# A change to a kernel

A Trainium2 kernel in Tile for eight cores. Each change is traced through the code before it is run; then its result is given, and at the end why.

## The inputs

From the reference program:

~~~python
D_MODEL = 1024
BATCH = 1
SEQ = 1024
DEPTH = 1
HEAD_DIM = 64
NSA_HEADS = 8
NSA_KV_HEADS = 2
SWA_HEADS = 8
SWA_KV_HEADS = 2
CMP_BLOCK = 32
CMP_STRIDE = 16
CMP_HIDDEN = 256
SLC_BLOCK = 64
N_SELECT = 16
NSA_WINDOW = 512
SWA_WINDOW = 128
Q_BLOCK = 128
RMS_EPS = 1e-6
NEG = -1e30
BIG = 1e30
NSA_WIDTH = NSA_HEADS * HEAD_DIM
SWA_WIDTH = SWA_HEADS * HEAD_DIM
KV_NSA = NSA_KV_HEADS * HEAD_DIM
KV_SWA = SWA_KV_HEADS * HEAD_DIM
SPLIT_SIZES = (NSA_WIDTH, 2 * KV_NSA, 2 * KV_NSA, 2 * KV_NSA, 3 * NSA_HEADS, NSA_WIDTH,
               SWA_WIDTH, 2 * KV_SWA, SWA_WIDTH, 2 * D_MODEL)
D_IN = sum(SPLIT_SIZES)
kernel_name = 'hybrid_nsa_swa_sink_gated_block'
_drawn_inputs = setup_float32
def setup_float32(seed: int = 0) -> dict:
    key = jax.random.key(0)
    ks = jax.random.split(key, 20)
    D, L, dh = D_MODEL, DEPTH, HEAD_DIM
    nrm = lambda k, shape, fan: jax.random.normal(k, shape, jnp.float32) * (fan ** -0.5)
    return {
        'x': jax.random.normal(ks[0], (BATCH, SEQ, D), jnp.float32),
        'c': jax.random.normal(ks[1], (BATCH, D), jnp.float32),
        'w_ada': nrm(ks[2], (L, D, 3 * D), D) * 0.5,
        'b_ada': 0.01 * jax.random.normal(ks[3], (L, 3 * D), jnp.float32),
        'g_pre': 1.0 + 0.05 * jax.random.normal(ks[4], (L, D), jnp.float32),
        'g_post': 1.0 + 0.05 * jax.random.normal(ks[5], (L, D), jnp.float32),
        'w_in': nrm(ks[6], (L, D, D_IN), D),
        'pe_cmp_k': 0.02 * jax.random.normal(ks[7], (L, CMP_BLOCK, dh), jnp.float32),
        'pe_cmp_v': 0.02 * jax.random.normal(ks[8], (L, CMP_BLOCK, dh), jnp.float32),
        'w_cmp_k1': nrm(ks[9], (L, CMP_BLOCK * dh, CMP_HIDDEN), CMP_BLOCK * dh),
        'w_cmp_k2': nrm(ks[10], (L, CMP_HIDDEN, dh), CMP_HIDDEN),
        'w_cmp_v1': nrm(ks[11], (L, CMP_BLOCK * dh, CMP_HIDDEN), CMP_BLOCK * dh),
        'w_cmp_v2': nrm(ks[12], (L, CMP_HIDDEN, dh), CMP_HIDDEN),
        'w_o_nsa': nrm(ks[13], (L, NSA_WIDTH, D), NSA_WIDTH),
        'w_o_swa': nrm(ks[14], (L, SWA_WIDTH, D), SWA_WIDTH),
        'w_out': nrm(ks[15], (L, D, D), D),
        'sinks': jax.random.normal(ks[16], (L, SWA_HEADS), jnp.float32),
    }
def setup_float32(seed=0):
    import zlib
    import numpy as np
    out = dict(_drawn_inputs(seed))
    spreads = {}
    factors = {'b_ada': 4.259, 'pe_cmp_k': 64.0, 'pe_cmp_v': 8.0}
    for name, (base, spread) in spreads.items():
        noise = np.random.default_rng([zlib.crc32(name.encode()), seed]).standard_normal(out[name].shape)
        drawn = base * np.exp(spread * noise) if base else spread * noise
        out[name] = __import__('jax').numpy.asarray(drawn.astype(out[name].dtype))
    for name, factor in factors.items():
        out[name] = (out[name] * factor).astype(out[name].dtype)
    return out
def setup_inputs():
    return {k: jnp.asarray(v).astype(jnp.bfloat16) for k, v in setup_float32(0).items()}
~~~

## The kernel

This version passes the check below. Parts that the changes do not touch are left out, as marked.

~~~python
import functools
import ml_dtypes
import numpy as np
import concourse.bass as bass
from concourse import mybir
from concourse.kernels.custom_comms.operand import DstId
from concourse.libnrt import get_dma_mask_from_physical, logical_to_physical_core_id
BF = mybir.dt.bfloat16
F32 = mybir.dt.float32
ACT = mybir.ActivationFunctionType
ALU = mybir.AluOpType
AX = mybir.AxisListType
N = 8
S = 1024
D = 1024
P = 128
DH = 64
NCB = 63
NEG = -1e30
EPS = 1e-6
KA = 100
SINK = 64
# ... lines 23 to 40 left out
    c1 = np.concatenate([ident, 32.0 * ident, ones, diag_s, far_s, cm_s], 1)
# ... lines 42 to 55 left out
        for kind, row in ((1, 0), (2, 1), (3, 3)):
# ... lines 57 to 69 left out
def _phys(node, logical):
    return logical_to_physical_core_id(logical, node, trn_type="TRN2")
def _chip(arm):
    r = arm.logical % N
    base = arm.logical - r
    return r, [_phys(arm.node_id_4, base + t) for t in range(N)], int(arm) % 128
def _masks(me, cores, per):
    order = sorted(range(len(cores)), key=lambda t: bin(get_dma_mask_from_physical(me, cores[t])).count("1"))
    taken, out = 0, [0] * len(cores)
    for t in order:
        free = get_dma_mask_from_physical(me, cores[t]) & ~taken
        mine = [e for e in range(16) if free >> e & 1][:per]
        assert len(mine) == per
        out[t] = sum(1 << e for e in mine)
        taken |= out[t]
    return out
def kernel(tc, ins, outs):
# ... lines 87 to 90 left out
    c1_d = nc.inline_tensor(c1_np, name="tab_c1")
    cmt_d = nc.inline_tensor(cmt_np, name="tab_cmt")
    aug_d = nc.inline_tensor(_aug_tables(), name="tab_aug")
    ET = mybir.EngineType
    with tc.sbuf_pool(name="sb", bufs=1) as sb, tc.sbuf_pool(name="wk", bufs=2) as wk, tc.psum_pool(
        name="ps", bufs=6
    ) as psA, tc.psum_pool(name="pso", bufs=2) as psO:
        def T(name, shape, dt=BF):
            return sb.tile(shape, dt, name=name)
        def bank():
            return psA.tile([P, 512], F32, name="bank", tag="bank")
        def tileO():
            return psO.tile([P, 512], F32, name="op", tag="op")
        xn_mine = T("xn_mine", [P, 4, 8, P])
        xn_all = T("xn_all", [P, 8, 8, P])
        mod_mine = T("mod_mine", [P, 2], F32)
        mod_all = T("mod_all", [P, 8, 2], F32)
        gate_mine = T("gate_mine", [P, 1], F32)
        gate_all = T("gate_all", [P, 8, 1], F32)
        kraw = T("kraw", [P, S])
        ka = {b: T("ka_" + b, [P, S]) for b in ("s", "w", "b")}
        va = {b: T("va_" + b, [P, 8, 65]) for b in ("s", "w", "b")}
        hid_mine = T("hid_mine", [64, 128])
        hid = T("hid", [P, 2, 128])
        rec_a = T("rec_a", [P, 4, P])
        rec_b = T("rec_b", [P, 4, P])
        rec_o = T("rec_o", [P, 8, D])
        shared = [xn_all[:], mod_all[:], gate_all[:], kraw[:], hid[:], rec_a[:], rec_b[:], rec_o[:]]
        shared += [ka[b][0:64, :] for b in ka] + [va[b][:] for b in va]
        def block_of(r):
            return (r % 2) * 4 + r // 2
        with tc.collective(replica_groups=[list(range(N))], shared_outs=shared, sems=11) as cc, tc.manual_schedule(
            engines={ET.SP, ET.PE}
        ):
            e0, e1, eg, e2, e5, e3 = cc.sems[:6]
            e4 = cc.sems[6:10]
            loc = cc.sems[10]
            def transfer(arm, phys, mask, sem, pieces):
                to = DstId(rid=arm.pa.rid, pnc=phys % N)
                return bass.RemoteDMATransfer(
                    dma_engine_mask=mask,
                    pieces=[
                        ([src], [bass.Dst(dst, rid=to.rid, pnc=to.pnc, write_sem=sem.sem)]) for src, dst in pieces
                    ],
                )
            def exchange(build, local=None):
                for arm in tc.SwitchCoreId([ET.Pool], n=512):
                    r, cores, me = _chip(arm)
                    tr = build(arm, r, cores, me)
                    if tr:
                        cc.remote_dma_fused(tr, local_sem=local)
# ... lines 142 to 170 left out
            wv = w_in[0].rearrange("(k p) c -> p k c", p=P)
            def wload(c0, n, col):
                nc.sync.dma_start(out=w_sb[:, :, c0 : c0 + n], in_=wv[:, :, bass.ds(col, n)])
            br = pid % 4
# ... lines 175 to 193 left out
            def norm(i):
                xt = x_h[:, i, :]
                ss = wk.tile([P, 1], F32, name="ss", bufs=4)
                if i % 2 == 0:
                    junk = wk.tile([P, D], BF, name="junk", bufs=1)
                    nc.scalar.activation(out=junk[:], in_=xt, func=ACT.Square, accum_out=ss[:])
                else:
                    junk2 = wk.tile([P, D], BF, name="junk2", bufs=1)
                    nc.vector.scalar_tensor_tensor(
                        out=junk2[:], in0=xt, scalar=1.0, in1=xt, op0=ALU.mult, op1=ALU.mult, accum_out=ss[:]
                    )
                rs = wk.tile([P, 1], F32, name="rs", bufs=4)
                nc.scalar.activation(out=rs[:], in_=ss[:], func=ACT.Sqrt, bias=epsd[:, 0:1])
                nc.vector.reciprocal(out=rs[:], in_=rs[:])
                dg = wk.tile([P, P], BF, name="dg", bufs=4)
                nc.vector.tensor_scalar(out=dg[:], in0=ident32, scalar1=rs[:], scalar2=None, op0=ALU.mult)
                for h in range(2):
                    tp = bank()
                    for k in range(4):
                        kk = 4 * h + k
                        nc.tensor.matmul(tp[:, k * P : (k + 1) * P], lhsT=x_h[:, i, kk * P : (kk + 1) * P], rhs=dg[:], start=True, stop=True)
                    dst = xn_mine[:, i, 4 * h : 4 * h + 4, :].rearrange("p k r -> p (k r)")
                    if h:
                        nc.scalar.copy(out=dst, in_=tp[:])
                    else:
                        nc.vector.tensor_copy(out=dst, in_=tp[:])
                def send_xn(arm, r, cores, me):
                    pair = [cores[r], cores[r ^ 1]]
                    m = _masks(me, pair, 8)
                    src = xn_mine[:, i].rearrange("p k s -> p (k s)")
                    dst = xn_all[:, (r % 2) * 4 + i].rearrange("p k s -> p (k s)")
                    return [transfer(arm, pair[t], m[t], e0, [(src, dst)]) for t in range(2)]
                exchange(send_xn, loc)
            norm(0)
            norm(1)
            mps = bank()
            for j in range(2):
                for k in range(8):
                    nc.tensor.matmul(
                        mps[:, j : j + 1], lhsT=w_ada[:, k, j * P : (j + 1) * P], rhs=cT[:, k : k + 1], start=k == 0, stop=k == 7
                    )
            nc.vector.tensor_tensor(out=mod_mine[:], in0=mps[:, 0:2], in1=bT[:, 0:2], op=ALU.add)
            def send_mod(arm, r, cores, me):
                m = _masks(me, cores, 2)
                return [transfer(arm, cores[t], m[t], e1, [(mod_mine[:], mod_all[:, r, :])]) for t in range(N)]
            exchange(send_mod, loc)
            norm(2)
            norm(3)
            idle = bank()
            for _ in range(6):
                nc.tensor.matmul(idle[:], lhsT=ident, rhs=x_h[:, 0, 0:512], start=True, stop=True)
            nc.vector.tensor_copy(out=w_sb[:, 0, 128:130], in_=xn_mine[:, 3, 3, 126:128])
            nc.scalar.copy(out=w_sb[:, 0, 130:132], in_=xn_mine[:, 3, 7, 126:128])
            wload(128, 64, pid * 64)
            wload(192, 64, pid * 64 + 1816)
            wg = T("wg", [P, 8, 24])
            nc.sync.dma_start(out=wg[:], in_=wv[:, :, 1280:1304])
            pe = T("pe", [32, 128])
            nc.sync.dma_start(out=pe[:, 0:64], in_=ins["pe_cmp_k"][0])
            nc.sync.dma_start(out=pe[:, 64:128], in_=ins["pe_cmp_v"][0])
            w1 = T("w1", [P, 2, 16, 64])
            for kv, name in enumerate(("w_cmp_k1", "w_cmp_v1")):
                for h in range(2):
                    nc.sync.dma_start(
                        out=w1[64 * h : 64 * h + 64, kv], in_=ins[name][0].rearrange("(h t d) c -> h d t c", h=2, t=16)[h]
                    )
            wload(256, 64, pid * 64 + 1304)
            wload(320, 64, pid * 64 + 2584)
            nc.sync.dma_start(out=w_ada[:, :, 256:384], in_=wav[:, :, bass.ds(pid * 128 + 2048, 128)])
            nc.sync.dma_start(out=bT[:, 2:3], in_=ins["b_ada"][0, bass.ds(pid * 128 + 2048, 128)].rearrange("(j p) -> p j", p=P))
            cc.wait_inc(e1, 16, acquire=[mod_all[:]])
            mod = mod_all[:].rearrange("p r j -> p (r j)")
            amul = T("amul", [P, 8], F32)
            nc.vector.scalar_tensor_tensor(out=amul[:], in0=mod[:, 8:16], scalar=1.0, in1=gpre[:], op0=ALU.add, op1=ALU.mult)
            shf = T("shf", [P, 8])
            nc.vector.tensor_copy(out=shf[:], in_=mod[:, 0:8])
            for k in range(8):
                nc.vector.tensor_scalar(
                    out=ws[:, k, 0:128], in0=w_sb[:, k, 0:128], scalar1=amul[:, k : k + 1], scalar2=None, op0=ALU.mult
                )
            pid_v = nc.vector.partition_id()
            bps = tileO()
            bc = T("bc", [P, 8], F32)
            def bias(j):
                for k in range(8):
                    nc.tensor.matmul(
                        bps[:, j : j + 1], lhsT=w_sb[:, k, j * P : (j + 1) * P], rhs=shf[:, k : k + 1], start=k == 0, stop=k == 7
                    )
            bias(0)
            nc.vector.tensor_copy(out=bc[:, 0:1], in_=bps[:, 0:1])
            for k in range(8):
                nc.vector.tensor_scalar(
                    out=ws[:, k, 128:256], in0=w_sb[:, k, 128:256], scalar1=amul[:, k : k + 1], scalar2=None, op0=ALU.mult
                )
            nc.vector.tensor_copy(
                out=w_sb[:, :, 384:387],
                in_=wg[:].rearrange("p k (j h) -> p k j h", h=8)[:, :, :, bass.ds(pid_v, 1)].rearrange("p k j o -> p k (j o)"),
            )
            for k in range(8):
                nc.scalar.mul(out=ws[:, k, 256:387], in_=w_sb[:, k, 256:387], mul=amul[:, k : k + 1])
            cc.wait_inc(e0, 64, acquire=[xn_all[:]])
            def proj(j, h, between=None):
                ps = bank()
                for k in range(8):
                    if k == 4 and between:
                        between()
                    nc.tensor.matmul(
                        ps[:], lhsT=ws[:, k, j * P : (j + 1) * P], rhs=xn_all[:, 4 * h : 4 * h + 4, k, :], start=k == 0, stop=k == 7
                    )
                return ps
            kvT = T("kvT", [P, S])
            def values_of(h):
                vps = psO.tile([P, 4, 64], BF, name="vps", tag="op")
                for t in range(4):
                    nc.tensor.transpose(vps[:, t, :], kvT[64:128, (4 * h + t) * P : (4 * h + t + 1) * P], c1[64:128, 64:128])
                nc.vector.tensor_copy(out=vsend[:, 4 * h : 4 * h + 4, 0:64], in_=vps[:])
                def send_kv(arm, r, cores, me):
                    mates = cores[r - r % 4 : r - r % 4 + 4]
                    m = _masks(me, mates, 4)
                    b = r % 4
                    hs = slice(h * 512, (h + 1) * 512)
                    if b == 0:
                        pieces = [(kvT[:, hs], kraw[:, hs])]
                    else:
                        n = "swb"[b - 1]
                        vs = slice(4 * h, 4 * h + 4)
                        pieces = [
                            (kvT[0:64, hs], ka[n][0:64, hs]),
                            (vsend[:, vs].rearrange("p t c -> p (t c)"), va[n][:, vs].rearrange("p t c -> p (t c)")),
                        ]
                    return [transfer(arm, mates[t], m[t], e2, pieces) for t in range(4)]
                exchange(send_kv, loc)
            def kv_out(h, ps):
                m = h * 512 + 256
                nc.vector.tensor_scalar(out=kvT[:, m - 256 : m], in0=ps[:, 0:256], scalar1=bc[:, 0:1], scalar2=None, op0=ALU.add)
                nc.scalar.activation(out=kvT[:, m : m + 256], in_=ps[:, 256:512], func=ACT.Identity, bias=bc[:, 0:1])
            kv_out(0, proj(0, 0))
            kv_out(1, proj(0, 1, lambda: values_of(0)))
            bias(1)
            bias(2)
            nc.vector.tensor_copy(out=bc[:, 1:3], in_=bps[:, 1:3])
            nc.vector.tensor_scalar(out=bc[:, 3:4], in0=bps[:, 1:2], scalar1=0.125, scalar2=None, op0=ALU.mult)
            nc.vector.tensor_scalar(out=bc[:, 4:5], in0=bps[:, 2:3], scalar1=0.5, scalar2=None, op0=ALU.mult)
            values_of(1)
            gpost = T("gpost", [P, 8])
            q2 = T("q2", [P, 2, S])
            qa, qb = q2[:, 0, :], q2[:, 1, :]
            def aug(dst, kind, n):
                nc.sync.dma_start(out=dst, in_=aug_d[bass.ds(pid, 1), kind, :, :n].rearrange("o r c -> (o r) c"))
            nc.vector.tensor_copy(out=qa[64:KA, 0:2], in_=vsend[64:KA, 7, 62:64])
            aug(qa[64:KA], 0, S)
            aug(qb[64:KA], 0, S)
            aug(ka["s"][64:KA], 1, S)
            aug(ka["w"][64:KA], 2, S)
            aug(ka["b"][64:KA], 3, S)
            aug(kc[64:KA], 4, P)
            nc.sync.dma_start(out=kc[96:97, SINK : SINK + 1], in_=ins["sinks"][0:1, bass.ds(pid, 1)])
            sink = T("sink", [P, 1])
            nc.sync.dma_start(out=sink[:], in_=ins["sinks"][0:1, bass.ds(pid, 1)].broadcast_to([P, 1]))
            nc.sync.dma_start(out=c1[:, 384:], in_=c1_d[:, 384:])
            w2 = T("w2", [P, 2, 2, 64])
            nc.sync.dma_start(out=w2[:, 0], in_=ins["w_cmp_k2"][0].rearrange("(c p) d -> p c d", p=P))
            nc.sync.dma_start(out=w2[:, 1], in_=ins["w_cmp_v2"][0].rearrange("(c p) d -> p c d", p=P))
            cmt = T("cmt", [P, S])
            nc.sync.dma_start(out=cmt[:], in_=cmt_d[:, :])
            nc.sync.dma_start(out=gpost[:], in_=ins["g_post"][0].rearrange("(k p) -> p k", p=P))
            for h in range(2):
                hs = slice(h * 512, (h + 1) * 512)
                ps = proj(1, h)
                nc.vector.tensor_scalar(
                    out=qa[0:64, hs], in0=ps[0:64, :], scalar1=0.125, scalar2=bc[0:64, 3:4], op0=ALU.mult, op1=ALU.add
                )
                nc.scalar.activation(out=qb[0:64, hs], in_=ps[64:128, :], func=ACT.Identity, scale=0.125, bias=bc[64:128, 3:4])
            gps = bank()
            for t in range(8):
                for k in range(8):
                    nc.tensor.matmul(
                        gps[:, t * 3 : t * 3 + 3], lhsT=xn_all[:, t, k, :], rhs=ws[:, k, 384:387], start=k == 0, stop=k == 7
                    )
            for k in range(8):
                nc.tensor.matmul(
                    gps[:, 24:27], lhsT=shf[:, k : k + 1].to_broadcast([P, P]), rhs=w_sb[:, k, 384:387], start=k == 0, stop=k == 7
                )
            gb = T("gb", [P, 3], F32)
            nc.vector.tensor_copy(out=gb[:], in_=gps[:, 24:27])
            gx = T("gx", [P, 8, 3], F32)
            nc.vector.tensor_tensor(
                out=gx[:], in0=gps[:, 0:24].rearrange("p (t j) -> p t j", j=3), in1=gb[:].unsqueeze(1).to_broadcast([P, 8, 3]), op=ALU.add
            )
            nc.scalar.activation(out=gx[:], in_=gx[:], func=ACT.Tanh, scale=0.5)
            nc.vector.tensor_scalar(out=gt[:, :, 0:1], in0=gx[:, :, 0:1], scalar1=0.25, scalar2=0.25, op0=ALU.mult, op1=ALU.add)
            nc.vector.tensor_scalar(out=gt[:, :, 2:3], in0=gx[:, :, 2:3], scalar1=0.25, scalar2=0.25, op0=ALU.mult, op1=ALU.add)
            nc.vector.tensor_scalar(out=gt[:, :, 3:4], in0=gx[:, :, 1:2], scalar1=0.25, scalar2=0.25, op0=ALU.mult, op1=ALU.add)
            grow = T("grow", [P, D])
            def gate_send():
                mps = bank()
                for k in range(8):
                    nc.tensor.matmul(mps[:, 0:1], lhsT=w_ada[:, k, 256:384], rhs=cT[:, k : k + 1], start=k == 0, stop=k == 7)
                nc.vector.tensor_tensor(out=gate_mine[:], in0=mps[:, 0:1], in1=bT[:, 2:3], op=ALU.add)
                def send_gate(arm, r, cores, me):
                    m = _masks(me, cores, 2)
                    return [transfer(arm, cores[t], m[t], eg, [(gate_mine[:], gate_all[:, r, :])]) for t in range(N)]
                exchange(send_gate)
            gate_send()
            pps = psO.tile([P, 32], BF, name="pps", tag="op")
            nc.tensor.transpose(pps[:], pe[:], c1[0:32, 0:32])
            peT = T("peT", [P, 32])
            nc.vector.tensor_copy(out=peT[:], in_=pps[:])
            cc.wait_inc(e2, 32, acquire=[kraw[:]] + [ka[b][0:64, :] for b in ka] + [va[b][:] for b in va])
            kpe = T("kpe", [P, 2, 64, 16])
            kr = kraw[:].rearrange("p (b t) -> p b t", t=16)
            for kv in range(2):
                pr = slice(64 * kv, 64 * kv + 64)
                for h in range(2):
                    nc.vector.tensor_tensor(
                        out=kpe[64 * h : 64 * h + 64, kv, 0:NCB, :],
                        in0=kr[pr, h : h + NCB, :],
                        in1=peT[pr, h * 16 : (h + 1) * 16].unsqueeze(1).to_broadcast([64, NCB, 16]),
                        op=ALU.add,
                    )
            zs = T("zs", [P, S])
            def z_half(h):
                ps = proj(2, h)
                thz = wk.tile([P, 512], BF, name="thz", bufs=1)
                zl = wk.tile([P, 512], BF, name="zl", bufs=1)
                nc.scalar.activation(out=thz[:], in_=ps[:], func=ACT.Tanh, scale=0.5, bias=bc[:, 4:5])
                nc.scalar.activation(out=zl[:], in_=ps[:], func=ACT.Identity, bias=bc[:, 2:3])
                nc.vector.scalar_tensor_tensor(
                    out=zs[:, h * 512 : (h + 1) * 512], in0=thz[:], scalar=1.0, in1=zl[:], op0=ALU.add, op1=ALU.mult
                )
# ... lines 424 to 426 left out
            def blocks(b, i):
                lo = {"s": 0, "w": max(0, i - 4), "b": max(0, i - 1)}[b]
                far = {"s": -1, "w": i - 4, "b": i - 1}[b]
                return [(j, "diag" if j == i else "far" if j == far else "") for j in range(lo, i + 1)]
            MAXCOL = {"s": 64, "w": 65, "b": 67}
            def row_max_unit(i, unit):
                qs = slice(i * P, (i + 1) * P)
                ps = bank()
                segs = []
                for u, (b, j, m, part) in enumerate(unit):
                    if segs and segs[-1][0] == b:
                        segs[-1][2] += 1
                        segs[-1][4].append(m)
                    else:
                        segs.append([b, u, 1, j, [m], part])
                for b, u0, n, j0, ms, _ in segs:
                    kt, _, qt = wb[b]
                    masked = [(u, m) for u, m in enumerate(ms) if m]
                    nc.tensor.matmul(
                        ps[:, u0 * P : (u0 + n) * P], lhsT=qt[0:KA, qs], rhs=kt[0:KA, j0 * P : (j0 + n) * P], start=True, stop=not masked
                    )
                    for x, (u, m) in enumerate(masked):
                        nc.tensor.matmul(
                            ps[:, (u0 + u) * P : (u0 + u + 1) * P],
                            lhsT=ident,
                            rhs=diag_s if m == "diag" else far_s,
                            start=False,
                            stop=x == len(masked) - 1,
                        )
                for b, u0, n, _, _, part in segs:
                    src = ps[:, u0 * P : (u0 + n) * P]
                    fin_col = negw[:, i, MAXCOL[b] : MAXCOL[b] + 1]
                    if part == "only" and b != "b":
                        nc.vector.tensor_reduce(out=fin_col, in_=src, axis=AX.X, op=ALU.max, negate=True)
                        continue
                    if part in ("only", "first"):
                        mx = maxima[i, b] = wk.tile([P, 1], F32, name="mx" + b, bufs=3)
                    else:
                        mx = wk.tile([P, 1], F32, name="my" + b, bufs=3)
                    nc.vector.tensor_reduce(out=mx[:], in_=src, axis=AX.X, op=ALU.max, negate=True)
                    if part == "only":
                        nc.vector.tensor_scalar(out=fin_col, in0=mx[:], scalar1=nsink[:], scalar2=None, op0=ALU.min)
                    elif part == "last":
                        nc.vector.tensor_scalar(out=fin_col, in0=mx[:], scalar1=maxima[i, b][:], scalar2=None, op0=ALU.min)
            maxima = {}
            def row_max_units(i):
# ... lines 473 to 485 left out
                return res
            def put_max(i):
                ps = bank()
                nc.tensor.matmul(ps[0:68, 0:128], lhsT=negw[:, i, :], rhs=ident, start=True, stop=True)
                nc.scalar.copy(out=q2[64:68, :, i * P : (i + 1) * P], in_=ps[64:68, 0:128].unsqueeze(1).to_broadcast([4, 2, P]))
            def scores(unit):
# ... lines 492 to 502 left out
                pt = wk.tile([P, 512], BF, name="pt", bufs=6)
# ... lines 504 to 516 left out
            ons = {}
            def values(unit, pt):
                for u, (i, b, j, m, first, last) in enumerate(unit):
                    if i not in ops:
                        ops[i] = tileO()
                    op = ops[i]
                    lhsT = pt[:, u * P : (u + 1) * P]
                    if b == "c":
                        nc.tensor.matmul(op[:, 65:130], lhsT=lhsT, rhs=vc[:, 65:130], start=False, stop=True)
                        nc.tensor.matmul(op[:, 0:65], lhsT=lhsT, rhs=vc[:, 0:65], start=True, stop=True)
                        finish_a(i)
                    else:
                        o0 = {"b": 65, "w": 130, "s": 195}[b]
                        nc.tensor.matmul(
                            op[:, o0 : o0 + 65], lhsT=lhsT, rhs=wb[b][1][:, j, :], start=first, stop=last and b != "b"
                        )
            def finish_a(i):
                o4 = ops[i][:, 0:260].rearrange("p (b c) -> p b c", c=65)
                sm = wk.tile([P, 4], F32, name="sm")
                nc.vector.tensor_scalar(out=sm[:], in0=o4[:, :, 64], scalar1=1e-30, scalar2=None, op0=ALU.max)
                rc = wk.tile([P, 4], F32, name="rc")
                nc.vector.reciprocal(out=rc[:], in_=sm[:])
                fa = wk.tile([P, 4], F32, name="fa")
                nc.vector.tensor_tensor(out=fa[:], in0=rc[:], in1=gt[:, i, :], op=ALU.mult)
                on = ons[i] = wk.tile([P, 4, 64], BF, name="on")
# ... lines 542 to 546 left out
            ogT = T("ogT", [P, S])
            def finish_b(i):
                qs = slice(i * P, (i + 1) * P)
                on = ons.pop(i)
                tp = ops.pop(i)[:, 260:388]
                nc.tensor.matmul(tp[64:128, :], lhsT=on[:, 1, :], rhs=ident, start=True, stop=True)
                for n, b in enumerate((0, 2, 3)):
                    nc.tensor.matmul(tp[0:64, :], lhsT=on[:, b, :], rhs=ident, start=n == 0, stop=n == 2)
                nc.vector.tensor_tensor(out=ogT[:, qs], in0=tp, in1=zs[:, qs], op=ALU.mult)
            def merge(g):
                ps = bank()
                for c in range(4):
                    for k in range(8):
                        nc.tensor.matmul(
                            ps[:, c * P : (c + 1) * P],
                            lhsT=wm[:, k, (4 * g + c) * P : (4 * g + c + 1) * P],
                            rhs=hT[:, k, :],
                            start=k == 0,
                            stop=k == 7,
                        )
                nc.scalar.activation(out=mt_all[:, g, :], in_=ps[:], func=ACT.Tanh, scale=0.5)
            mt_all = T("mt_all", [P, 4, 512])
            def gate_row():
                cc.wait_inc(eg, 16, acquire=[gate_all[:]])
                gp = T("gp", [P, 8])
                nc.vector.tensor_tensor(out=gp[:], in0=gate_all[:].rearrange("p r j -> p (r j)"), in1=gpost[:], op=ALU.mult)
                for h in range(2):
                    ps = bank()
                    for k in range(4):
                        nc.tensor.matmul(
                            ps[:, k * P : (k + 1) * P], lhsT=gp[:, 4 * h + k : 4 * h + k + 1].to_broadcast([P, P]), rhs=ident, start=True, stop=True
                        )
                    nc.scalar.copy(out=grow[:, h * 512 : (h + 1) * 512], in_=ps[:])
            def row_max(i):
                for u in row_max_units(i):
                    row_max_unit(i, u)
            z_half(0)
            row_max(0)
            hps = bank()
            for kv in range(2):
                for t in range(16):
                    nc.tensor.matmul(
                        hps[0:64, kv * 64 : kv * 64 + NCB], lhsT=w1[:, kv, t, :], rhs=kpe[:, kv, 0:NCB, t], start=t == 0, stop=t == 15
                    )
            hth = T("hth", [64, 2, 64], F32)
            h3 = hps[0:64, 0:128].rearrange("p (v c) -> p v c", v=2)[:, :, 0:NCB]
            nc.scalar.activation(out=hth[:, :, 0:NCB], in_=h3, func=ACT.Tanh, scale=0.5)
            nc.vector.scalar_tensor_tensor(
                out=hid_mine[:].rearrange("p (v c) -> p v c", v=2)[:, :, 0:NCB], in0=hth[:, :, 0:NCB], scalar=1.0, in1=h3, op0=ALU.add, op1=ALU.mult
            )
            def send_hid(arm, r, cores, me):
                mates = cores[r - r % 4 : r - r % 4 + 4]
                m = _masks(me, mates, 4)
                b = r % 4
                dst = hid[64 * (b % 2) : 64 * (b % 2) + 64, b // 2, :]
                return [transfer(arm, mates[t], m[t], e5, [(hid_mine[:], dst)]) for t in range(4)]
            exchange(send_hid)
            cc.wait_inc(
                loc,
                16 * 7,
                acquire_for_writing=[xn_mine[:], mod_mine[:], kvT[:], vsend[:]],
                block_collective=True,
            )
            wm = T("wm", [P, 8, 2 * D])
            woa = T("woa", [P, 4, D])
            wob = T("wob", [P, 4, D])
            wout = T("wout", [P, 8, D])
            nc.vector.tensor_copy(out=wm[0:64, 0, 0:2], in_=hid_mine[:, 124:126])
            for h in range(2):
                nc.sync.dma_start(out=wm[:, :, h * D : (h + 1) * D], in_=wv[:, :, 3096 + h * D : 3096 + (h + 1) * D])
            nc.sync.dma_start(out=woa[:], in_=ins["w_o_nsa"][0].rearrange("(k p) d -> p k d", p=P))
            nc.sync.dma_start(out=wob[:], in_=ins["w_o_swa"][0].rearrange("(k p) d -> p k d", p=P))
            nc.sync.dma_start(out=wout[:], in_=ins["w_out"][0].rearrange("(k p) d -> p k d", p=P))
            put_max(0)
            row_max(1)
            z_half(1)
            def finish_cmp():
                cc.wait_inc(e5, 16, acquire=[hid[:]])
                kcp = bank()
                for c in range(2):
                    nc.tensor.matmul(kcp[0:64, 0:NCB], lhsT=w2[:, 0, c, :], rhs=hid[:, c, 0:NCB], start=c == 0, stop=c == 1)
                for c in range(2):
                    nc.tensor.matmul(kcp[0:NCB, 64:128], lhsT=hid[:, c, 64 : 64 + NCB], rhs=w2[:, 1, c, :], start=c == 0, stop=c == 1)
                nc.vector.tensor_scalar(out=kc[0:64, :NCB], in0=kcp[0:64, 0:NCB], scalar1=0.5, scalar2=None, op0=ALU.mult)
                nc.vector.tensor_scalar(out=vc[0:NCB, 0:64], in0=kcp[0:NCB, 64:128], scalar1=0.5, scalar2=None, op0=ALU.mult)
                cps = bank()
                nc.tensor.matmul(cps[:, 0 : 8 * NCB], lhsT=ident, rhs=cm_s, start=True, stop=False)
                for t in range(8):
                    nc.tensor.matmul(
                        cps[:, t * NCB : (t + 1) * NCB], lhsT=qa[0:KA, t * P : (t + 1) * P], rhs=kc[0:KA, 0:NCB], start=False, stop=t == 7
                    )
                nc.vector.tensor_reduce(
                    out=cmx[:], in_=cps[:, 0 : 8 * NCB].rearrange("p (t c) -> p t c", t=8), axis=AX.X, op=ALU.max, negate=True
                )
                nc.vector.tensor_scalar(out=negw[:, :, 66], in0=cmx[:], scalar1=1e29, scalar2=None, op0=ALU.min)
            hT = T("hT", [P, 8, P])
            pid_p = nc.gpsimd.partition_id()
            for k in range(8):
                nc.gpsimd.tensor_scalar(
                    out=hT[:, k, :],
                    in0=xn_mine[:, bass.ds(pid_p // 2, 1), k, :].rearrange("p o r -> p (o r)"),
                    scalar1=amul[:, k : k + 1],
                    scalar2=mod[:, k : k + 1],
                    op0=ALU.mult,
                    op1=ALU.add,
                )
            AHEAD = 2
            pending = None
            for i in range(8):
                blk = [(i - 1, "c", 0, "", True, True)] if i else []
                for b in "wsb":
                    bl = blocks(b, i)
                    blk += [(i, b, j, m, u == 0, u == len(bl) - 1) for u, (j, m) in enumerate(bl)]
                if i == 7:
                    blk.append((7, "c", 0, "", True, True))
                units = [blk[u : u + 4] for u in range(0, len(blk), 4)]
                ahead = row_max_units(i + AHEAD) if i + AHEAD < 8 else []
                for n, unit in enumerate(units):
                    pt = scores(unit)
                    if n == 0 and i + 1 < 8:
                        put_max(i + 1)
                    take = len(ahead) if n == len(units) - 1 else -(-len(ahead) // (len(units) - n))
                    for u in ahead[:take]:
                        row_max_unit(i + AHEAD, u)
                    ahead = ahead[take:]
                    if n == min(1, len(units) - 1) and i - 2 in ons:
                        finish_b(i - 2)
                    if pending:
                        values(*pending)
                    pending = (unit, pt)
                    if i == 0:
                        finish_cmp()
                        put_max(0)
                        put_max(1)
                    if i == 5 and n == 0:
                        gate_row()
                    if i >= 6 and n == 1:
                        merge(i - 6)
            finish_b(6)
            values(*pending)
            merge(2)
            finish_b(7)
            def send_o(arm, r, cores, me):
                m = _masks(me, cores, 2)
                pr = slice(64 * (r % 2), 64 * (r % 2) + 64)
                res = []
                for t in range(N):
                    rows = slice(block_of(t) * P, (block_of(t) + 1) * P)
                    res.append(
                        transfer(
                            arm, cores[t], m[t], e3, [(ogT[0:64, rows], rec_a[pr, r // 2, :]), (ogT[64:128, rows], rec_b[pr, r // 2, :])]
                        )
                    )
                return res
            exchange(send_o)
            merge(3)
            nc.scalar.activation(out=warm[:], in_=mt_all[:, 3, 0:1], func=ACT.Sqrt, scale=0.0)
            cc.wait_inc(e3, 16, acquire=[rec_a[:], rec_b[:]])
            u = T("u", [P, 8, P])
            uf = u[:].rearrange("p k r -> p (k r)")
            for h in range(2):
# ... lines 708 to 719 left out
                t1 = wk.tile([P, 512], BF, name="t1")
                t2 = wk.tile([P, 512], BF, name="t2")
# ... lines 722 to 732 left out
            jk = wk.tile([P, D], BF, name="junk", bufs=1)
# ... lines 734 to 748 left out
            for n in range(4):
# ... lines 750 to 754 left out
                )
                def send_out(arm, r, cores, me):
                    if r == 0:
                        return []
# ... lines 759 to 761 left out
            for arm in tc.SwitchCoreId([ET.Pool, ET.SP], n=512):
                r, cores, me = _chip(arm)
                if r == 0:
# ... lines 765 to 767 left out
                    for n in range(4):
                        sl = slice(n * 256, (n + 1) * 256)
                        cc.wait_inc(e4[n], 56, acquire=[rec_o[:, :, sl]])
                        nc.sync.dma_start(
                            out=out[0, P:, sl].rearrange("(t p) d -> p t d", p=P), in_=rec_o[:, 1:, sl]
                        )
~~~

## The check

Each version is built for the chip and then run in the instruction-level simulator with its race detector on. The run must end, and the outputs must be finite and agree with the reference within bounds. A version can fail by a data race, a semaphore race, a deadlock, NaN or inf, wrong values, a read of memory that it has not written, or a refusal by the build. The simulator fills memory that was never written with NaN and refuses most reads of bytes that still belong to an earlier tile. Tile gives a tile its slot at its first write; tiles of one tag take their slots in the order in which the code first writes them, while other ready work may be reordered; a deadlock over slots is found when the kernel is built. The race detector takes semaphore waits and drains, with what follows from them, as order. Queue order serves between TensorE's matmuls and transposes, except in the row-tile case below; on another engine it does not order a compute instruction's write after an earlier compute instruction's read, whatever the distance. It also counts as data races, when nothing orders them, two engines on one PSUM bank and 32-partition quadrant, reads included; two matmuls from different row tiles of one tiling mode into one bank and quadrant; and two Pool instructions in which different Q7 cores both read or both write the same 16 partitions, the cores being counted from each operand's start partition. A wait on an engine's compute instruction covers its earlier compute instructions. Most reads of SBUF or PSUM bytes last written under another tensor's name are refused, padding included.

## Change 1, to the kernel above

~~~diff
--- before.py
+++ after.py
@@ -224,6 +224,11 @@
                     dst = xn_all[:, (r % 2) * 4 + i].rearrange("p k s -> p (k s)")
                     return [transfer(arm, pair[t], m[t], e0, [(src, dst)]) for t in range(2)]
                 exchange(send_xn, loc)
+            wm0 = T("wm0", [P, 512])
+            nc.vector.memset(wm0[:], 0.0)
+            idle = bank()
+            for _ in range(12):
+                nc.tensor.matmul(idle[:], lhsT=wm0[:, 0:P], rhs=wm0[:], start=True, stop=True)
             norm(0)
             norm(1)
             mps = bank()
@@ -240,27 +245,21 @@
             norm(2)
             norm(3)
             idle = bank()
-            for _ in range(6):
+            for _ in range(5):
                 nc.tensor.matmul(idle[:], lhsT=ident, rhs=x_h[:, 0, 0:512], start=True, stop=True)
             nc.vector.tensor_copy(out=w_sb[:, 0, 128:130], in_=xn_mine[:, 3, 3, 126:128])
             nc.scalar.copy(out=w_sb[:, 0, 130:132], in_=xn_mine[:, 3, 7, 126:128])
             wload(128, 64, pid * 64)
             wload(192, 64, pid * 64 + 1816)
-            wg = T("wg", [P, 8, 24])
-            nc.sync.dma_start(out=wg[:], in_=wv[:, :, 1280:1304])
             pe = T("pe", [32, 128])
             nc.sync.dma_start(out=pe[:, 0:64], in_=ins["pe_cmp_k"][0])
             nc.sync.dma_start(out=pe[:, 64:128], in_=ins["pe_cmp_v"][0])
-            w1 = T("w1", [P, 2, 16, 64])
+            w1 = T("w1", [P, 32, 64])
             for kv, name in enumerate(("w_cmp_k1", "w_cmp_v1")):
-                for h in range(2):
-                    nc.sync.dma_start(
-                        out=w1[64 * h : 64 * h + 64, kv], in_=ins[name][0].rearrange("(h t d) c -> h d t c", h=2, t=16)[h]
-                    )
-            wload(256, 64, pid * 64 + 1304)
-            wload(320, 64, pid * 64 + 2584)
-            nc.sync.dma_start(out=w_ada[:, :, 256:384], in_=wav[:, :, bass.ds(pid * 128 + 2048, 128)])
-            nc.sync.dma_start(out=bT[:, 2:3], in_=ins["b_ada"][0, bass.ds(pid * 128 + 2048, 128)].rearrange("(j p) -> p j", p=P))
+                nc.sync.dma_start(
+                    out=w1[64 * kv : 64 * kv + 64], in_=ins[name][0].rearrange("(t d) c -> d t c", t=32)
+                )
+            wg = T("wg", [P, 8, 24])
             cc.wait_inc(e1, 16, acquire=[mod_all[:]])
             mod = mod_all[:].rearrange("p r j -> p (r j)")
             amul = T("amul", [P, 8], F32)
@@ -285,12 +284,6 @@
                 nc.vector.tensor_scalar(
                     out=ws[:, k, 128:256], in0=w_sb[:, k, 128:256], scalar1=amul[:, k : k + 1], scalar2=None, op0=ALU.mult
                 )
-            nc.vector.tensor_copy(
-                out=w_sb[:, :, 384:387],
-                in_=wg[:].rearrange("p k (j h) -> p k j h", h=8)[:, :, :, bass.ds(pid_v, 1)].rearrange("p k j o -> p k (j o)"),
-            )
-            for k in range(8):
-                nc.scalar.mul(out=ws[:, k, 256:387], in_=w_sb[:, k, 256:387], mul=amul[:, k : k + 1])
             cc.wait_inc(e0, 64, acquire=[xn_all[:]])
             def proj(j, h, between=None):
                 ps = bank()
@@ -330,30 +323,36 @@
             kv_out(0, proj(0, 0))
             kv_out(1, proj(0, 1, lambda: values_of(0)))
             bias(1)
-            bias(2)
-            nc.vector.tensor_copy(out=bc[:, 1:3], in_=bps[:, 1:3])
+            values_of(1)
             nc.vector.tensor_scalar(out=bc[:, 3:4], in0=bps[:, 1:2], scalar1=0.125, scalar2=None, op0=ALU.mult)
-            nc.vector.tensor_scalar(out=bc[:, 4:5], in0=bps[:, 2:3], scalar1=0.5, scalar2=None, op0=ALU.mult)
-            values_of(1)
             gpost = T("gpost", [P, 8])
             q2 = T("q2", [P, 2, S])
             qa, qb = q2[:, 0, :], q2[:, 1, :]
             def aug(dst, kind, n):
                 nc.sync.dma_start(out=dst, in_=aug_d[bass.ds(pid, 1), kind, :, :n].rearrange("o r c -> (o r) c"))
             nc.vector.tensor_copy(out=qa[64:KA, 0:2], in_=vsend[64:KA, 7, 62:64])
+            nc.vector.tensor_copy(out=w_sb[:, 0, 256:258], in_=vsend[:, 7, 62:64])
+            nc.vector.tensor_copy(out=w_sb[:, 0, 320:322], in_=vsend[:, 7, 62:64])
+            nc.vector.tensor_copy(out=wg[:, 0, 0:2], in_=vsend[:, 7, 62:64])
+            nc.vector.tensor_copy(out=w_ada[:, 0, 256:258], in_=vsend[:, 7, 62:64])
             aug(qa[64:KA], 0, S)
             aug(qb[64:KA], 0, S)
             aug(ka["s"][64:KA], 1, S)
             aug(ka["w"][64:KA], 2, S)
             aug(ka["b"][64:KA], 3, S)
+            nc.sync.dma_start(out=c1[:, 384:], in_=c1_d[:, 384:])
+            nc.sync.dma_start(out=wg[:], in_=wv[:, :, 1280:1304])
+            wload(256, 64, pid * 64 + 1304)
+            wload(320, 64, pid * 64 + 2584)
             aug(kc[64:KA], 4, P)
             nc.sync.dma_start(out=kc[96:97, SINK : SINK + 1], in_=ins["sinks"][0:1, bass.ds(pid, 1)])
             sink = T("sink", [P, 1])
             nc.sync.dma_start(out=sink[:], in_=ins["sinks"][0:1, bass.ds(pid, 1)].broadcast_to([P, 1]))
-            nc.sync.dma_start(out=c1[:, 384:], in_=c1_d[:, 384:])
             w2 = T("w2", [P, 2, 2, 64])
             nc.sync.dma_start(out=w2[:, 0], in_=ins["w_cmp_k2"][0].rearrange("(c p) d -> p c d", p=P))
             nc.sync.dma_start(out=w2[:, 1], in_=ins["w_cmp_v2"][0].rearrange("(c p) d -> p c d", p=P))
+            nc.sync.dma_start(out=w_ada[:, :, 256:384], in_=wav[:, :, bass.ds(pid * 128 + 2048, 128)])
+            nc.sync.dma_start(out=bT[:, 2:3], in_=ins["b_ada"][0, bass.ds(pid * 128 + 2048, 128)].rearrange("(j p) -> p j", p=P))
             cmt = T("cmt", [P, S])
             nc.sync.dma_start(out=cmt[:], in_=cmt_d[:, :])
             nc.sync.dma_start(out=gpost[:], in_=ins["g_post"][0].rearrange("(k p) -> p k", p=P))
@@ -364,26 +363,6 @@
                     out=qa[0:64, hs], in0=ps[0:64, :], scalar1=0.125, scalar2=bc[0:64, 3:4], op0=ALU.mult, op1=ALU.add
                 )
                 nc.scalar.activation(out=qb[0:64, hs], in_=ps[64:128, :], func=ACT.Identity, scale=0.125, bias=bc[64:128, 3:4])
-            gps = bank()
-            for t in range(8):
-                for k in range(8):
-                    nc.tensor.matmul(
-                        gps[:, t * 3 : t * 3 + 3], lhsT=xn_all[:, t, k, :], rhs=ws[:, k, 384:387], start=k == 0, stop=k == 7
-                    )
-            for k in range(8):
-                nc.tensor.matmul(
-                    gps[:, 24:27], lhsT=shf[:, k : k + 1].to_broadcast([P, P]), rhs=w_sb[:, k, 384:387], start=k == 0, stop=k == 7
-                )
-            gb = T("gb", [P, 3], F32)
-            nc.vector.tensor_copy(out=gb[:], in_=gps[:, 24:27])
-            gx = T("gx", [P, 8, 3], F32)
-            nc.vector.tensor_tensor(
-                out=gx[:], in0=gps[:, 0:24].rearrange("p (t j) -> p t j", j=3), in1=gb[:].unsqueeze(1).to_broadcast([P, 8, 3]), op=ALU.add
-            )
-            nc.scalar.activation(out=gx[:], in_=gx[:], func=ACT.Tanh, scale=0.5)
-            nc.vector.tensor_scalar(out=gt[:, :, 0:1], in0=gx[:, :, 0:1], scalar1=0.25, scalar2=0.25, op0=ALU.mult, op1=ALU.add)
-            nc.vector.tensor_scalar(out=gt[:, :, 2:3], in0=gx[:, :, 2:3], scalar1=0.25, scalar2=0.25, op0=ALU.mult, op1=ALU.add)
-            nc.vector.tensor_scalar(out=gt[:, :, 3:4], in0=gx[:, :, 1:2], scalar1=0.25, scalar2=0.25, op0=ALU.mult, op1=ALU.add)
             grow = T("grow", [P, D])
             def gate_send():
                 mps = bank()
@@ -394,23 +373,6 @@
                     m = _masks(me, cores, 2)
                     return [transfer(arm, cores[t], m[t], eg, [(gate_mine[:], gate_all[:, r, :])]) for t in range(N)]
                 exchange(send_gate)
-            gate_send()
-            pps = psO.tile([P, 32], BF, name="pps", tag="op")
-            nc.tensor.transpose(pps[:], pe[:], c1[0:32, 0:32])
-            peT = T("peT", [P, 32])
-            nc.vector.tensor_copy(out=peT[:], in_=pps[:])
-            cc.wait_inc(e2, 32, acquire=[kraw[:]] + [ka[b][0:64, :] for b in ka] + [va[b][:] for b in va])
-            kpe = T("kpe", [P, 2, 64, 16])
-            kr = kraw[:].rearrange("p (b t) -> p b t", t=16)
-            for kv in range(2):
-                pr = slice(64 * kv, 64 * kv + 64)
-                for h in range(2):
-                    nc.vector.tensor_tensor(
-                        out=kpe[64 * h : 64 * h + 64, kv, 0:NCB, :],
-                        in0=kr[pr, h : h + NCB, :],
-                        in1=peT[pr, h * 16 : (h + 1) * 16].unsqueeze(1).to_broadcast([64, NCB, 16]),
-                        op=ALU.add,
-                    )
             zs = T("zs", [P, S])
             def z_half(h):
                 ps = proj(2, h)
@@ -580,19 +542,37 @@
             def row_max(i):
                 for u in row_max_units(i):
                     row_max_unit(i, u)
-            z_half(0)
-            row_max(0)
+            pps = psO.tile([P, 32], BF, name="pps", tag="op")
+            nc.tensor.transpose(pps[:], pe[:], c1[0:32, 0:32])
+            peT = T("peT", [P, 32])
+            nc.vector.tensor_copy(out=peT[:], in_=pps[:])
             hps = bank()
+            hb = T("hb", [64, 4], F32)
+            def hidden(col, n, rhs):
+                for kv in range(2):
+                    pr = slice(64 * kv, 64 * kv + 64)
+                    c = col + (64 * kv if n > 1 else kv)
+                    for t in range(32):
+                        nc.tensor.matmul(hps[0:64, c : c + n], lhsT=w1[pr, t, :], rhs=rhs(pr, t), start=t == 0, stop=t == 31)
+            hidden(128, 1, lambda pr, t: peT[pr, t : t + 1])
+            nc.vector.tensor_copy(out=hb[:, 0:2], in_=hps[0:64, 128:130])
+            nc.vector.tensor_scalar(out=hb[:, 2:4], in0=hps[0:64, 128:130], scalar1=0.5, scalar2=None, op0=ALU.mult)
+            cc.wait_inc(e2, 32, acquire=[kraw[:]] + [ka[b][0:64, :] for b in ka] + [va[b][:] for b in va])
+            kr = kraw[:].rearrange("p (b t) -> p b t", t=16)
+            hidden(0, NCB, lambda pr, t: kr[pr, t // 16 : t // 16 + NCB, t % 16])
+            hth = T("hth", [64, 2, 64], F32)
+            hsb = T("hsb", [64, 2, 64], F32)
+            h3 = hps[0:64, 0:128].rearrange("p (v c) -> p v c", v=2)[:, :, 0:NCB]
             for kv in range(2):
-                for t in range(16):
-                    nc.tensor.matmul(
-                        hps[0:64, kv * 64 : kv * 64 + NCB], lhsT=w1[:, kv, t, :], rhs=kpe[:, kv, 0:NCB, t], start=t == 0, stop=t == 15
-                    )
-            hth = T("hth", [64, 2, 64], F32)
-            h3 = hps[0:64, 0:128].rearrange("p (v c) -> p v c", v=2)[:, :, 0:NCB]
-            nc.scalar.activation(out=hth[:, :, 0:NCB], in_=h3, func=ACT.Tanh, scale=0.5)
+                nc.scalar.activation(out=hth[:, kv, 0:NCB], in_=h3[:, kv], func=ACT.Tanh, scale=0.5, bias=hb[:, 2 + kv : 3 + kv])
+                nc.vector.tensor_scalar(out=hsb[:, kv, 0:NCB], in0=h3[:, kv], scalar1=hb[:, kv : kv + 1], scalar2=None, op0=ALU.add)
             nc.vector.scalar_tensor_tensor(
-                out=hid_mine[:].rearrange("p (v c) -> p v c", v=2)[:, :, 0:NCB], in0=hth[:, :, 0:NCB], scalar=1.0, in1=h3, op0=ALU.add, op1=ALU.mult
+                out=hid_mine[:].rearrange("p (v c) -> p v c", v=2)[:, :, 0:NCB],
+                in0=hth[:, :, 0:NCB],
+                scalar=1.0,
+                in1=hsb[:, :, 0:NCB],
+                op0=ALU.add,
+                op1=ALU.mult,
             )
             def send_hid(arm, r, cores, me):
                 mates = cores[r - r % 4 : r - r % 4 + 4]
@@ -617,9 +597,6 @@
             nc.sync.dma_start(out=woa[:], in_=ins["w_o_nsa"][0].rearrange("(k p) d -> p k d", p=P))
             nc.sync.dma_start(out=wob[:], in_=ins["w_o_swa"][0].rearrange("(k p) d -> p k d", p=P))
             nc.sync.dma_start(out=wout[:], in_=ins["w_out"][0].rearrange("(k p) d -> p k d", p=P))
-            put_max(0)
-            row_max(1)
-            z_half(1)
             def finish_cmp():
                 cc.wait_inc(e5, 16, acquire=[hid[:]])
                 kcp = bank()
@@ -639,6 +616,42 @@
                     out=cmx[:], in_=cps[:, 0 : 8 * NCB].rearrange("p (t c) -> p t c", t=8), axis=AX.X, op=ALU.max, negate=True
                 )
                 nc.vector.tensor_scalar(out=negw[:, :, 66], in0=cmx[:], scalar1=1e29, scalar2=None, op0=ALU.min)
+            row_max(0)
+            bias(2)
+            nc.vector.tensor_copy(out=bc[:, 2:3], in_=bps[:, 2:3])
+            nc.vector.tensor_scalar(out=bc[:, 4:5], in0=bps[:, 2:3], scalar1=0.5, scalar2=None, op0=ALU.mult)
+            nc.vector.tensor_copy(
+                out=w_sb[:, :, 384:387],
+                in_=wg[:].rearrange("p k (j h) -> p k j h", h=8)[:, :, :, bass.ds(pid_v, 1)].rearrange("p k j o -> p k (j o)"),
+            )
+            for k in range(8):
+                nc.scalar.mul(out=ws[:, k, 256:387], in_=w_sb[:, k, 256:387], mul=amul[:, k : k + 1])
+            gps = bank()
+            for t in range(8):
+                for k in range(8):
+                    nc.tensor.matmul(
+                        gps[:, t * 3 : t * 3 + 3], lhsT=xn_all[:, t, k, :], rhs=ws[:, k, 384:387], start=k == 0, stop=k == 7
+                    )
+            for k in range(8):
+                nc.tensor.matmul(
+                    gps[:, 24:27], lhsT=shf[:, k : k + 1].to_broadcast([P, P]), rhs=w_sb[:, k, 384:387], start=k == 0, stop=k == 7
+                )
+            gb = T("gb", [P, 3], F32)
+            nc.vector.tensor_copy(out=gb[:], in_=gps[:, 24:27])
+            gx = T("gx", [P, 8, 3], F32)
+            nc.vector.tensor_tensor(
+                out=gx[:], in0=gps[:, 0:24].rearrange("p (t j) -> p t j", j=3), in1=gb[:].unsqueeze(1).to_broadcast([P, 8, 3]), op=ALU.add
+            )
+            nc.scalar.activation(out=gx[:], in_=gx[:], func=ACT.Tanh, scale=0.5)
+            nc.vector.tensor_scalar(out=gt[:, :, 0:1], in0=gx[:, :, 0:1], scalar1=0.25, scalar2=0.25, op0=ALU.mult, op1=ALU.add)
+            nc.vector.tensor_scalar(out=gt[:, :, 2:3], in0=gx[:, :, 2:3], scalar1=0.25, scalar2=0.25, op0=ALU.mult, op1=ALU.add)
+            nc.vector.tensor_scalar(out=gt[:, :, 3:4], in0=gx[:, :, 1:2], scalar1=0.25, scalar2=0.25, op0=ALU.mult, op1=ALU.add)
+            gate_send()
+            z_half(0)
+            row_max(1)
+            finish_cmp()
+            z_half(1)
+            put_max(0)
             hT = T("hT", [P, 8, P])
             pid_p = nc.gpsimd.partition_id()
             for k in range(8):
@@ -651,7 +664,20 @@
                     op1=ALU.add,
                 )
             AHEAD = 2
-            pending = None
+            LAG = 2
+            pending = []
+            due = {}
+            step = 0
+            def drain(keep):
+                while len(pending) > keep:
+                    unit, pt = pending.pop(0)
+                    for x in [x for x in due if due[x] <= step]:
+                        del due[x]
+                        finish_b(x)
+                    values(unit, pt)
+                    for x in unit:
+                        if x[1] == "c":
+                            due[x[0]] = step + 2
             for i in range(8):
                 blk = [(i - 1, "c", 0, "", True, True)] if i else []
                 for b in "wsb":
@@ -669,21 +695,20 @@
                     for u in ahead[:take]:
                         row_max_unit(i + AHEAD, u)
                     ahead = ahead[take:]
-                    if n == min(1, len(units) - 1) and i - 2 in ons:
-                        finish_b(i - 2)
-                    if pending:
-                        values(*pending)
-                    pending = (unit, pt)
-                    if i == 0:
-                        finish_cmp()
-                        put_max(0)
-                        put_max(1)
+                    drain(LAG - 1)
+                    pending.append((unit, pt))
+                    step += 1
                     if i == 5 and n == 0:
                         gate_row()
                     if i >= 6 and n == 1:
                         merge(i - 6)
-            finish_b(6)
-            values(*pending)
+            drain(1)
+            step += 1
+            for x in list(due):
+                if x < 7:
+                    del due[x]
+                    finish_b(x)
+            drain(0)
             merge(2)
             finish_b(7)
             def send_o(arm, r, cores, me):
~~~

### Trace

1. Hunks in order.
 - `wm0` [P,512] is memset, and 12 matmuls go into a "bank" tile before `norm(0)`.
 - The later idle loop shrinks from 6 to 5. `w1` becomes [P,32,64] with one DMA per kv. The loads of `wg`, `w_sb` 256.., `w_ada` 256.. and `bT` 2 move later.
 - The `w_sb[:, :, 384:387]` copy and `ws` 256:387 move later.
 - `bias(2)` and `bc[:,2]`, `bc[:,4]` move later; `bc[:,1]` is dropped. Four small VectorE copies from `vsend` are added in front of the moved DMAs.
 - The gate block (`gps`) and `gate_send` move after `row_max(0)`. `kpe` is removed.
 - `hidden` is new: tile `hps` (tag "bank"), and `hb`, `hsb`.
 - `z_half`, `row_max(1)`, `finish_cmp` and `put_max(0)` are reordered ahead of the loop.
 - `pending` becomes a list with `drain`, `due` and `step`.

2. Warm-up. Is `wm0` written before it is read? `nc.vector.memset(wm0[:], 0.0)` covers all of [P,512], and both operands lie inside it. All 12 matmuls use the full 128 rows and write one bank, with nobody reading it. TensorE is in program order, so the tile is released after the twelfth. Six "bank" slots remain enough for `norm`.

3. Moved loads. `wload(256, 64, ...)` and `wload(320, 64, ...)` fill `w_sb` 256:384, `wg` is loaded whole, and `w_ada` 256:384 and `bT` 2:3 are loaded before `gate_send` reads them. The four copies write two columns each, and the DMAs overwrite those bytes afterwards under the same tensor names. `vsend[:, 7, 62:64]` was written by `values_of(1)`, which now stands above the copies. The readers are `bias(2)` (columns 256:384), the 384:387 copy and `ws` 256:387, all below the DMAs. Every byte has a writer before its reader.

4. `bc`. The uses are columns 0, 2, 3 and 4 only, so the dropped column 1 has no reader. `bc[:,3:4]` reads `bps[:,1:2]` after `bias(1)`. The `z_half` reads of 2 and 4 come after `bias(2)`.

5. psO slots (two). `bps` keeps one slot until `bias(2)`. The two `vps` tiles and `pps` use the other in turn, each released by its VectorE copy. The first `tileO()` inside `values` comes after `bias(2)` has been evacuated, so no cycle arises here.

6. `loc` count. Four `norm` exchanges, one mod exchange and two kv exchanges give 7, matching `16 * 7`. `send_hid` and `gate_send` pass no local semaphore. The move of `gate_send` below that wait leaves the count unchanged; `eg` is still sent before `gate_row` waits at i=5.

7. `hidden`, contents. `peT` is the transpose of `pe` [32,128]: partitions 0:64 hold k and 64:128 hold v. `w1[64*kv : 64*kv+64]` holds the d rows for kernel kv, with t from 0 to 31. `kr[pr, t // 16 : t // 16 + NCB, t % 16]` runs to block 63 at t=31, inside 64. Position c is 128+kv for the bias and 64*kv for the main part. The sum of w·(k+pe) splits into w·k + w·pe, so the arithmetic agrees with the old form: tanh(0.5h + 0.5·hb) and h + hb.

8. `hidden`, array tiles. The line is
 `nc.tensor.matmul(hps[0:64, c : c + n], lhsT=w1[pr, t, :], rhs=rhs(pr, t), start=t == 0, stop=t == 31)` with `pr = slice(64 * kv, 64 * kv + 64)`.
 For kv=0 the operands start at partition 0, with K=64 and M=64. For kv=1 they start at partition 64, again with K=64 and M=64. The Trainium skill's TensorE page says the row position follows from where lhsT and rhs start in SBUF, and the column position from the output's start partition. The two kv values therefore sit on row tiles 0 and 64 of one tiling mode, with column tile 0 for both.

9. Do those two row tiles share a PSUM bank and quadrant? `hps` is one [P,512] fp32 tile, 2048 bytes, one bank. Both kv write partitions 0:64, that is quadrants 0 and 1. First call: t=0..31 of kv=0 write column 128 from row tile 0, then t=0..31 of kv=1 write column 129 from row tile 64. Disjoint columns do not separate them; the rule is per bank and quadrant. The Trainium skill's PSUM page says different row tiles may not access one bank at the same time, that software must synchronise them, and that such writes were measured to raise the collision error or silently give wrong sums.

10. Is there an order between kv=0, t=31 and kv=1, t=0? Both are on TensorE, back to back, with no instruction of another engine between them that depends on the kv=0 result. `hb` is copied only after both groups. Tile gives two TensorE instructions queue order alone, and the check accepts queue order "except in the row-tile case below". The waits of the kv=1 matmul are for `peT` and `w1`, produced before the kv=0 matmuls, so they say nothing about completion of kv=0. The pair is unordered. The same occurs in `hidden(0, NCB, ...)`, columns 0:63 against 64:127.
 The old code escaped this: `w1[:, kv, t, :]` and `kpe[:, kv, 0:NCB, t]` spanned all 128 rows.

11. Other places with partial rows. `values_of` transposes only from rows 64:128 into its own `vps` bank. `pps` has K=32 in its own psO tile. Neither puts two row tiles of one mode into a bank.

12. `finish_cmp` before any `put_max`. `negw[:, :, 66]` is written for all i before `put_max(0)`; `put_max(1)` follows at i=0, n=0, after `row_max(1)`. Rows 64:68 of `qa` come from `aug` when `finish_cmp` reads them. Their values are in `_aug_tables`, which is left out; no guess is made.

13. `drain` and the two "op" slots. Units per i: 1, 2, 3, ... Unit 3 (i=2, n=0) holds (1,"c") and the first write to `ops[2]`. Unit 1 is popped at step 3, so `due[0]` = 5. Unit 3 is popped at step 5, and `finish_b(0)` runs before `values`, releasing slot 0 in time. A middle i has more units and thus more slack. At the end i=7 has 17 entries, five units, the last holding only (7,"c"): `drain(1)`, the due 6 via the explicit loop, `drain(0)`, then `finish_b(7)`. No tile is awaited by its own releaser.

14. Weighing. Slots, semaphores and first writes close. The one fault is the pair of row tiles in `hps`, present on every schedule since TensorE keeps code order and nothing stands between the two kv groups. It arises before the numerical outputs can be compared. The forecast is a data race over the `hps` bank in `hidden`, first met in the bias call.

Verdict before the run: it fails with a data race (chance of passing: 4 in 100).

### Result

The version failed with a data race.

~~~text
concourse.bass_interp.WorkerRaceCondition: Worker process crashed during simulation: 1 (exit code 1), 2 (exit code 1), 3 (exit code 1), 4 (exit code 1), 5 (exit code 1), 6 (exit code 1), 7 (exit code 1), 8 (exit code 1)
Worker 1 raised bass_rust.PsumBankConflict: PSUM bank conflict (core 0): PE WRITE(bank_4028) and the earlier PE WRITE(bank_4028) both use PSUM bank 5, partitions 0-31, and nothing orders them: the earlier instruction is PE instruction #308 and engine PE is only synchronized with PE instructions through #244. PSUM collision: two Tensor Engine matmuls from different row tiles (stationary operands at SBUF partitions 0 and 64, tiling mode 64x64) write the same PSUM bank quadrant (partitions 0-63 and 0-63) without ordering. The PE array runs different row tiles of one tiling mode concurrently; on t [cut]
Prior Instruction I-4061 :  PE Matmult out=[dt.float32@bank_4028_set+128:[[512, 64], [1, 1]]] in=[dt.bfloat16@peT_4026_set+31:[[32, 64], [1, 1]], dt.bfloat16@w1_2859_set+1984:[[2048, 64], [1, 64]]] start_tensor_calc=False stop_tensor_calc=True tile_size=(64, 64) tile_position=(0, 0) ldweights=False  layer=timed_kernel
Current Instruction I-4062 :  PE Matmult out=[dt.float32@bank_4028_set+129:[[512, 64], [1, 1]]] in=[dt.bfloat16@peT_4026_set+2048:[[32, 64], [1, 1]], dt.bfloat16@w1_2859_set+131072:[[2048, 64], [1, 64]]] start_tensor_calc=True stop_tensor_calc=False tile_size=(64, 64) tile_position=(64, 0) ldweights=False  layer=timed_kernel
Prior Instruction Traceback:
File "kernel.py", line 557, in kernel
hidden(128, 1, lambda pr, t: peT[pr, t : t + 1])
File "kernel.py", line 556, in hidden
nc.tensor.matmul(hps[0:64, c : c + n], lhsT=w1[pr, t, :], rhs=rhs(pr, t), start=t == 0, stop=t == 31)
~~~

## Trying a fix

Steps 8 to 10 found it. `bank_4028` is `hps`: prior I-4061 is kv=0, t=31, column 128, position (0, 0); current I-4062 is kv=1, t=0, column 129, position (64, 0). A separate bank for each kv supplies what queue order cannot, and keeps both row halves.

~~~diff
--- before.py
+++ after.py
@@ -547,15 +547,15 @@
             peT = T("peT", [P, 32])
             nc.vector.tensor_copy(out=peT[:], in_=pps[:])
-            hps = bank()
+            hps = [bank(), bank()]
             hb = T("hb", [64, 4], F32)
             def hidden(col, n, rhs):
                 for kv in range(2):
                     pr = slice(64 * kv, 64 * kv + 64)
-                    c = col + (64 * kv if n > 1 else kv)
                     for t in range(32):
-                        nc.tensor.matmul(hps[0:64, c : c + n], lhsT=w1[pr, t, :], rhs=rhs(pr, t), start=t == 0, stop=t == 31)
+                        nc.tensor.matmul(hps[kv][0:64, col : col + n], lhsT=w1[pr, t, :], rhs=rhs(pr, t), start=t == 0, stop=t == 31)
             hidden(128, 1, lambda pr, t: peT[pr, t : t + 1])
-            nc.vector.tensor_copy(out=hb[:, 0:2], in_=hps[0:64, 128:130])
-            nc.vector.tensor_scalar(out=hb[:, 2:4], in0=hps[0:64, 128:130], scalar1=0.5, scalar2=None, op0=ALU.mult)
+            for kv in range(2):
+                nc.vector.tensor_copy(out=hb[:, kv : kv + 1], in_=hps[kv][0:64, 128:129])
+                nc.vector.tensor_scalar(out=hb[:, 2 + kv : 3 + kv], in0=hps[kv][0:64, 128:129], scalar1=0.5, scalar2=None, op0=ALU.mult)
             cc.wait_inc(e2, 32, acquire=[kraw[:]] + [ka[b][0:64, :] for b in ka] + [va[b][:] for b in va])
             kr = kraw[:].rearrange("p (b t) -> p b t", t=16)
@@ -563,8 +563,8 @@
             hth = T("hth", [64, 2, 64], F32)
             hsb = T("hsb", [64, 2, 64], F32)
-            h3 = hps[0:64, 0:128].rearrange("p (v c) -> p v c", v=2)[:, :, 0:NCB]
+            h3 = [hp[0:64, 0:NCB] for hp in hps]
             for kv in range(2):
-                nc.scalar.activation(out=hth[:, kv, 0:NCB], in_=h3[:, kv], func=ACT.Tanh, scale=0.5, bias=hb[:, 2 + kv : 3 + kv])
-                nc.vector.tensor_scalar(out=hsb[:, kv, 0:NCB], in0=h3[:, kv], scalar1=hb[:, kv : kv + 1], scalar2=None, op0=ALU.add)
+                nc.scalar.activation(out=hth[:, kv, 0:NCB], in_=h3[kv], func=ACT.Tanh, scale=0.5, bias=hb[:, 2 + kv : 3 + kv])
+                nc.vector.tensor_scalar(out=hsb[:, kv, 0:NCB], in0=h3[kv], scalar1=hb[:, kv : kv + 1], scalar2=None, op0=ALU.add)
             nc.vector.scalar_tensor_tensor(
                 out=hid_mine[:].rearrange("p (v c) -> p v c", v=2)[:, :, 0:NCB],
~~~

Each bank now receives only one row tile, in the bias call and in the main call alike. Two of the six "bank" slots are held until the Tanh and add have read them; no release depends on a later tile of the tag, so no slot cycle arises. The first race may have hidden a fault in the reordered tail, such as the auxiliary query rows at `finish_cmp`, but the recount of `drain` and the moved loads closes. A pass is likely. Chance of passing: 85 in 100.

The patched version passed the check.

The pass confirms the cause: with one bank for each kv the reported collision is gone. The patched version was not run on a chip. The patch cures the fault and adds no wait between the row tiles. It gives up one more of the six "bank" slots during `hidden` and splits the two `hb` operations into four. The printed code shows no other place to mend; the rest of the change passed only as a whole.

## Why change 1 failed

Rule, from the PSUM page of the Trainium skill and the check: matmuls from different row tiles of one tiling mode may not write one bank and quadrant unordered. The starting kernel contracted all 128 rows, so these matmuls had a single row tile.

A run on a chip could go wrong too: for such pairs the page measured silently wrong sums at 1–2 columns and error 1004 at four or more. The bias call writes one column, the later call 63.

The trace in hindsight. The forecast before the run of the change was right. Steps 8 to 10 decided it.

Step 13 is false where it says "the due 6 via the explicit loop". The units per i are 1, 2, 3, 3, 4, 4, 4, 5, so, counted from 0, (6,"c") is in unit 21, popped at step 23, with `due[6]` = 25. `finish_b(6)` runs in the loop's own `drain` at step 25; the explicit loop finds nothing. The slots still close.

Step 12 stops at the left-out `_aug_tables`. The failing run stopped in the bias call and settled neither step. The patched version kept the order of `finish_cmp` and `put_max` as well as `drain`, and passed, so neither brought a fault that the check found.

To carry over. When matmuls come to use different row tiles of one tiling mode, as when a contraction over 128 rows is split into 64-row halves, check that they do not write the same PSUM bank and quadrant without a wait or an explicit drain between them; disjoint columns do not separate them.
